# A change to a kernel

A Trainium2 kernel in Tile. Each change is traced through the code before it is run; then its result is given, and at the end why.

## The inputs

From the reference program:

~~~python
D_MODEL = 2048
BATCH = 1
SEQ = 256
DEPTH = 2
GRID_W = 64
N_BRANCH = 4
BRANCH_W = D_MODEL // N_BRANCH
SHORT_CONV = 3
HEAD_DIM = 64
N_Q_HEADS = BRANCH_W // HEAD_DIM
N_KV_HEADS = 2
KV_W = N_KV_HEADS * HEAD_DIM
Q_BLOCK = 128
ROPE_THETA = 10000.0
RWKV_N = 64
RWKV_H = BRANCH_W // RWKV_N
DECAY_LORA = 96
ICLR_LORA = 96
LONG_CONV = 31
RMS_EPS = 1e-6
GN_EPS = 64e-5
LN_EPS = 1e-5
SPLIT_SIZES = (
    BRANCH_W, BRANCH_W, BRANCH_W, BRANCH_W,
    BRANCH_W, KV_W, KV_W, BRANCH_W,
    BRANCH_W, BRANCH_W, BRANCH_W, BRANCH_W,
    BRANCH_W, BRANCH_W, BRANCH_W,
    N_BRANCH * D_MODEL,
)
P_IN = 13 * BRANCH_W + 2 * KV_W + N_BRANCH * D_MODEL
kernel_name = "bidir_parallel_hybrid_conv_gqa_rwkv7_conformer"
_first_inputs = setup_inputs
_narrow_inputs = setup_inputs
~~~

The reference program's inputs, by name, type and shape:

~~~text
x: float32 [1, 256, 2048]
norm_g: float32 [2, 2048]
w_in: float32 [2, 2048, 15104]
b_gate: float32 [2, 4, 2048]
conv_a_w: float32 [2, 3, 512]
q_norm_g: float32 [2, 64]
k_norm_g: float32 [2, 64]
w0: float32 [2, 2, 512]
w_lora_a: float32 [2, 2, 2048, 96]
w_lora_b: float32 [2, 2, 96, 512]
a0: float32 [2, 2, 512]
a_lora_a: float32 [2, 2, 2048, 96]
a_lora_b: float32 [2, 2, 96, 512]
mu_rkv: float32 [2, 2, 3, 512]
k_k: float32 [2, 512]
k_a: float32 [2, 512]
r_k: float32 [2, 8, 64]
gn_g: float32 [2, 512]
gn_b: float32 [2, 512]
dw_w: float32 [2, 31, 512]
dw_b: float32 [2, 512]
ln_g: float32 [2, 512]
ln_b: float32 [2, 512]
w_branch: float32 [2, 4, 512, 2048]
w_out: float32 [2, 2048, 2048]
final_norm_g: float32 [2048]
~~~

## The kernel

This version passes the check below. Parts that the changes do not touch are left out, as marked.

~~~python
import math
from contextlib import ExitStack
import numpy as np
import concourse.bass as bass
import concourse.tile as tile
from concourse import mybir
from concourse._compat import with_exitstack
F32 = mybir.dt.float32
F32R = mybir.dt.float32r
AF = mybir.ActivationFunctionType
ALU = mybir.AluOpType
AX = mybir.AxisListType
PSUM = bass.MemoryType.PSUM
DRAM = bass.MemoryType.DRAM
P = 128
D = 2048
S = 256
DEPTH = 2
W = 512
KT = D // P
NT = W // P
CH = 64
NCH = S // CH
LORA = 96
DECAY = math.exp(-0.5)
PAR = {}
# ... lines 27 to 32 left out
NPAR = _n
CST = {}
# ... lines 35 to 39 left out
NCST = _n
C_A, C_B, C_C, C_D = 0, 2048, 2048 + 1280, 2048 + 1280 + 2048
C_G = 13 * W + 256
def tile_order():
    o = []
    for p in range(NT):
        o.append(("c_k", p, [C_C + W + p * P + i for i in range(P)]))
        o.append(("c_r", p, [C_C + p * P + i for i in range(P)]))
        o.append(("c_v", p, [C_C + 2 * W + p * P + i for i in range(P)]))
    o.append(("k", 0, [C_B + W + i for i in range(P)]))
    o.append(("v", 0, [C_B + W + P + i for i in range(P)]))
    def hp(base, i):
        return [base + i * 64 + j for j in range(64)] + [base + (i + 4) * 64 + j for j in range(64)]
    for i in range(NT):
        o.append(("q", i, hp(C_B, i)))
    for i in range(NT):
        o.append(("b_z", i, hp(C_B + W + 256, i)))
    for i in range(NT):
        o.append(("d_gate", i, [C_D + W + i * P + j for j in range(P)]))
        o.append(("d_val", i, [C_D + i * P + j for j in range(P)]))
    for i in range(NT):
        o.append(("d_z", i, [C_D + 2 * W + i * P + j for j in range(P)]))
    for i in range(NT):
        o.append(("a_cg", i, [C_A + W + i * P + j for j in range(P)]))
        o.append(("a_x", i, [C_A + 2 * W + i * P + j for j in range(P)]))
        o.append(("a_bg", i, [C_A + i * P + j for j in range(P)]))
        o.append(("a_z", i, [C_A + 3 * W + i * P + j for j in range(P)]))
    for i in range(NT):
        o.append(("c_z", i, [C_C + 3 * W + i * P + j for j in range(P)]))
    return o
TILES = tile_order()
BR_ORDER = (0, 1, 3, 2)
def stream_order():
    t = lambda *names: [("B",) + x[:2] for n in names for x in TILES if x[0] in n]
    m = lambda br: [("M", br, g) for g in range(8)]
    return ([("L", j, 0) for j in range(3)] + t(("c_k", "c_r", "c_v"), ("k", "v"), ("q",), ("b_z",), ("a_cg", "a_x", "a_bg", "a_z")) + m(0)
            + t(("d_gate", "d_val"), ("d_z",), ("c_z",)) + m(1) + m(3) + m(2) + [("O", 0, g) for g in range(8)])
STREAM = stream_order()
NCHUNK = sum({"L": 2, "B": 2, "M": 5, "O": 4}[x[0]] for x in STREAM)
class Arena:
    U = 32
    TOP = 5 * 1024 // U
    def __init__(self, ap, words):
        self.ap, self.n = ap, words // self.U
        self.when = np.zeros(self.n, np.int64)
        self.used = np.zeros(self.n, bool)
        self.live = {}
        self.tick = 0
        self.peak = 0
    def get(self, words, keep=False):
        m = -(-words // self.U)
        self.tick += 1
        best = None
        run = 0
        for i in range(self.n):
            run = 0 if self.used[i] else run + 1
            if run >= m:
                j = i - m + 1
                key = j if keep else (j < self.n - self.TOP, int(self.when[j:i + 1].max()) if j >= self.n - self.TOP else 0, -j)
                if best is None or key < best[0]:
                    best = (key, j)
                    if keep:
                        break
        if best is None:
            raise MemoryError(f"arena: {words} words asked, {(~self.used).sum() * self.U} free, live "
                              + str(sorted((v[1] * self.U, v[2]) for v in self.live.values())))
        j = best[1]
        self.used[j:j + m] = True
        self.peak = max(self.peak, int(self.used.sum()) * self.U * 4)
        return j, m
    def put(self, j, m):
        self.tick += 1
        self.used[j:j + m] = False
        self.when[j:j + m] = self.tick
class Side:
    def __init__(self, gen, at):
        self.gen, self.at, self.alive = gen, at, True
class Engine:
    def __init__(self, k, name):
        self.k, self.name, self.real = k, name, getattr(k.tc.nc, name)
    def __getattr__(self, op):
        f = getattr(self.real, op)
        def call(out, *args, **kw):
            k = self.k
            if op == "dma_start":
                k.due = max(k.due, k.now) + k.DMA
            elif self.name == "tensor":
                rhs = kw.get("rhs", args[1])
                n = int(np.prod(out.shape[1:]))
                k.now += n * ((2 if op == "transpose" else 4) if rhs.dtype == F32 else 1) / 2400 + 0.003
                k.due = max(k.due, k.now + 0.2)
            else:
                n = max(int(np.prod(x.shape[1:])) for x in (out,) + args if hasattr(x, "shape"))
                cost = 0.06 + n / 960 if self.name == "vector" else 0.22 + n / 1400
                if self.name in k.clk:
                    start = max(k.clk[self.name], k.now)
                    k.clk[self.name] = start + cost
                    k.due = max(k.due, start) + cost + 0.1
                else:
                    k.due = max(k.due, k.now) + cost
            return f(out, *args, **kw)
        return call
class Clocked:
    def __init__(self, k):
        for n in ("tensor", "vector", "scalar", "gpsimd", "sync"):
            setattr(self, n, Engine(k, n))
class Kern:
    SLACK = 0.6
    LEAD = 3.0
    DMA = 2.5
    SLABS = 10
    ARENA = 474 * 32
    def __init__(self, ctx, tc, io):
        self.tc, self.io = tc, io
        self.now = self.due = 0.0
        self.clk = {"vector": 0.0, "scalar": 0.0}
        self.ring = [0.0] * 4
        self.nc = Clocked(self)
        pool = lambda name, space=None: ctx.enter_context(
            tc.tile_pool(name=name, bufs=1, space=space) if space else tc.tile_pool(name=name, bufs=1))
        self.cst = pool("cst")
        self.wp = pool("wp")
        self.sp = pool("sp")
        self.ps = pool("ps", PSUM)
        self.dr = pool("dr", DRAM)
        self.n = 0
        self.side = []
        self.arena = Arena(self.cst.tile([P, self.ARENA], F32, name="arena"), self.ARENA)
    def a(self, shape, keep=False):
        words = int(np.prod(shape[1:]))
        j, m = self.arena.get(words, keep)
        ap = self.arena.ap[:, j * Arena.U:j * Arena.U + words]
        if len(shape) > 2:
            names = "abcd"[:len(shape) - 1]
            ap = ap.rearrange(f"p ({' '.join(names)}) -> p {' '.join(names)}",
                              **{k: v for k, v in zip(names, shape[1:])})
        self.arena.live[id(ap)] = (ap, m, str(shape), j)
        return ap
    def f(self, *aps):
        for ap in aps:
            _, m, _, j = self.arena.live.pop(id(ap))
            self.arena.put(j, m)
    def slab(self, shape, dt=F32):
        self.n += 1
        return self.sp.tile(shape, dt, tag="slab", bufs=self.SLABS, name=f"slab_{self.n}")
    def scratch(self, shape):
        self.n += 1
        return self.dr.tile(shape, F32, name=f"scratch_{self.n}")
    def a1(self):
        return self.a([P, S])
    def psum(self, tag, bufs):
        self.n += 1
        return self.ps.tile([P, 512], F32, tag=tag, bufs=bufs, name=f"{tag}_{self.n}")
    def pside(self):
        self.ring = self.ring[1:] + [self.now + 1.5]
        return self.psum("sd", 4)
    def add(self, gen):
        e = Side(gen, self.now)
        self.side.append(e)
        return e
    def step(self, e):
        self.due = self.now
        c = next(e.gen, None)
        if c is None:
            e.alive = False
            self.side.remove(e)
        else:
            e.at = self.now + c if c > 0 else self.due + self.SLACK
    def pump(self):
        for e in list(self.side):
            if e.at <= self.now and self.clk["vector"] - self.now < self.LEAD and (
                    self.clk["scalar"] - self.now < self.LEAD) and self.ring[-3] <= self.now:
                self.step(e)
    def drain(self, e):
        t = self.now
        while e.alive:
            self.now += 0.2
            self.pump()
        if self.now > t + 2:
            print(f"layer {self.l}: {e.gen.__name__} late by {self.now - t:.1f}")
    def consts(self):
        nc = self.nc
        self.c = self.cst.tile([P, NCST], F32, name="consts")
        nc.scalar.dma_start(self.c, self.io["cst"])
        k = lambda n, w: self.c[:, CST[n]:CST[n] + w]
        self.ident, self.bdones, self.ones, self.perm = (k(n, P) for n in ("ident", "bdones", "ones", "perm"))
        self.cos, self.sin = k("cos", S), k("sin", S)
        self.mlow, self.mup, self.scan, self.i64 = k("mlow", CH), k("mup", 2 * P), k("scan", S), k("i64", CH)
        self.cen = k("cen", P)
        self.par = []
        for l in range(DEPTH):
            t = self.cst.tile([P, NPAR], F32, name=f"par{l}")
            nc.scalar.dma_start(t, self.io["par"][l])
            self.par.append(t)
        e = self.cst.tile([P, 4], F32, name="eps")
        for i, v in enumerate((1e-6, 64e-5, 1e-5)):
            nc.gpsimd.memset(e[:, i:i + 1], v)
        self.e_rms, self.e_gn, self.e_ln = (e[:, i:i + 1] for i in range(3))
        def zeros(name, shape):
            t = self.cst.tile(shape, F32, name=name)
            nc.gpsimd.memset(t, 0.0)
            return t
        self.kz = zeros("kz", [P, 2, S])
        self.bdA1 = zeros("bdA1", [P, NCH, P])
        self.bdAV = [zeros(f"bdAV{i}", [P, 2, 2, P]) for i in range(2)]
        self.bdBK = [zeros(f"bdBK{i}", [P, 2, 2, P]) for i in range(2)]
        self.bdM = [zeros(f"bdM{i}", [P, 2, P]) for i in range(2)]
        self.bdT = [zeros(f"bdT{i}", [P, NCH, P]) for i in range(2)]
        self.bdX = [zeros(f"bdX{i}", [P, NCH, CH]) for i in range(2)]
        self.bdS = [zeros(f"bdS{i}", [P, P]) for i in range(4)]
        self.nbd = 0
        self.nS = 0
    def pc(self, name, i=0):
        o = PAR[name] + i
        return self.par[self.l][:, o:o + 1]
    def stream(self):
        for l in range(DEPTH):
            for j in range(NCHUNK):
                yield self.io["w"][l, j]
    def wtile(self, tag, bufs, dt=F32):
        self.n += 1
        return self.wp.tile([P, 1024], dt, tag=tag, bufs=bufs, name=f"{tag}_{self.n}")
    def fetch(self):
        nc = self.nc
        src = next(self.src, None)
        if src is None:
            return False
        raw = self.wtile("raw", 3)
        hi = self.wtile("hi", 3, F32R)
        lo = self.wtile("lo", 3, F32R)
        with self.tc.high_priority():
            nc.sync.dma_start(raw, src)
            nc.scalar.activation(hi, raw, AF.Copy)
            nc.vector.tensor_tensor(lo, raw, hi.bitcast(F32), ALU.subtract)
        self.ready.append((hi, lo))
        return True
    def chunk(self):
        while len(self.ready) < 2 and self.fetch():
            pass
        return self.ready.pop(0)
    def passes(self, o, w, c, x, first, last):
        nc = self.nc
        hi, lo = w
        wh, wl = hi[:, c * P:(c + 1) * P], lo[:, c * P:(c + 1) * P]
        xh, xl = x[:, 0, :], x[:, 1, :]
        nc.tensor.matmul(o, wh, xh, start=first, stop=False)
        nc.tensor.matmul(o, wh, xl, start=False, stop=False)
        nc.tensor.matmul(o, wl, xh, start=False, stop=last)
    def tile_b(self, src, o=None):
        o = self.psum("mg", 2)[:, :S] if o is None else o
        for j in range(2):
            w = self.chunk()
            for kk in range(8):
                k = j * 8 + kk
                self.passes(o, w, kk, src[k // 4][:, k % 4], k == 0, k == KT - 1)
                self.pump()
        return o
    def tile_pair(self, src):
        ps = self.psum("mg", 2)
        for j in range(2):
            self.tile_b(src, ps[:, j * S:(j + 1) * S])
        return ps.rearrange("p (j t) -> p j t", j=2)
    def tile_branch(self, y):
        ps = self.psum("mb", 2)
        w = self.chunk()
        for j in range(2):
            for k in range(NT):
                self.passes(ps[:, j * S:(j + 1) * S], w, j * NT + k, y[:, k], k == 0, k == NT - 1)
                self.pump()
        return ps.rearrange("p (j t) -> p j t", j=2)
    def operand(self):
        return self.slab([P, 4, 2, S], F32R)
    def split(self, hi, lo, src, scale=1.0):
        nc = self.nc
        nc.scalar.activation(hi, src, AF.Copy, scale=scale)
        nc.vector.scalar_tensor_tensor(lo, src, scale, hi.bitcast(F32), ALU.mult, ALU.subtract)
    def new_rstd(self, sq):
        nc = self.nc
        ps = self.pside()[:, :S]
        nc.tensor.matmul(ps, self.ones, sq, start=True, stop=True)
        self.rbc = self.a([P, S], True)
        self.rsqrt(ps, 1.0 / D, self.e_rms, self.rbc)
    def first_x(self):
        nc = self.nc
        self.l = 0
        self.xT = [self.operand() for _ in range(4)]
        sq = []
        for g in range(4):
            xt = self.a([P, 4, S])
            nc.scalar.dma_start(xt, self.io["xT"][:, 4 * g:4 * g + 4, :])
            for j in range(4):
                self.split(self.xT[g][:, j, 0, :], self.xT[g][:, j, 1, :], xt[:, j], self.pc("norm_g", 4 * g + j))
            nc.scalar.activation(xt, xt, AF.Square)
            sq.append(xt)
        for g in (1, 2, 3):
            nc.vector.tensor_tensor(sq[0], sq[0], sq[g], ALU.add)
        nc.vector.tensor_tensor(sq[0][:, 0:2], sq[0][:, 0:2], sq[0][:, 2:4], ALU.add)
        nc.vector.tensor_tensor(sq[0][:, 0], sq[0][:, 0], sq[0][:, 1], ALU.add)
        self.new_rstd(sq[0][:, 0])
        self.f(*sq)
    def scaled(self, out, ps):
        self.nc.vector.tensor_tensor(out, ps, self.rbc[:ps.shape[0]], ALU.mult)
    def silu2(self, z):
        nc = self.nc
        s = self.a1()
        nc.scalar.activation(s, z, AF.Tanh, scale=0.5)
        nc.vector.scalar_tensor_tensor(z, s, 1.0, z, ALU.add, ALU.mult)
        self.f(s)
    def finish(self, ys, i, y):
        self.split(ys[:, i, 0, :], ys[:, i, 1, :], y)
    def rsqrt(self, ps, scale, eps, out):
        nc = self.nc
        nc.scalar.activation(out, ps, AF.Ln, scale=scale, bias=eps)
        nc.scalar.activation(out, out, AF.Exp, scale=-0.5)
    def branch_a(self, ys, i, cg, x, bg, z):
        nc = self.nc
        u = self.a([P, S + 2])
        nc.gpsimd.memset(u[:, 0:1], 0.0)
        nc.gpsimd.memset(u[:, S + 1:S + 2], 0.0)
        nc.vector.tensor_tensor(u[:, 1:S + 1], cg, x, ALU.mult)
        self.f(cg, x)
        yield 0.3
        y = self.a1()
        w = [self.pc("conv_a", j * NT + i) for j in range(3)]
        nc.vector.tensor_scalar(y, u[:, 0:S], w[0], None, ALU.mult)
        nc.vector.scalar_tensor_tensor(y, u[:, 1:S + 1], w[1], y, ALU.mult, ALU.add)
        nc.vector.scalar_tensor_tensor(y, u[:, 2:S + 2], w[2], y, ALU.mult, ALU.add)
        self.f(u)
        yield 0.9
        nc.vector.tensor_tensor(y, y, bg, ALU.mult)
        nc.vector.tensor_tensor(y, y, z, ALU.mult)
        self.finish(ys, i, y)
        self.f(bg, z, y)
        yield 1.1
    def head_rstd(self, xs):
# ... lines 375 to 379 left out
        for j in range(0, len(xs), 2):
            n = min(2, len(xs) - j)
            ps = self.pside()[:, :n * S]
            nc.tensor.matmul(ps, self.bdones, out[:, j:j + n].rearrange("p a t -> p (a t)"), start=True, stop=True)
            nc.scalar.activation(out[:, j:j + n], ps.rearrange("p (a t) -> p a t", a=n), AF.Ln,
                                 scale=1.0 / 64, bias=self.e_rms)
            yield 0.3
        nc.scalar.activation(out, out, AF.Exp, scale=-0.5)
        self.rs = out
        yield 0
    def norm_rope(self, x, rs, g, dst):
        nc = self.nc
        xn = self.a1()
        nc.vector.scalar_tensor_tensor(xn, x, g, rs, ALU.mult, ALU.mult)
        yield 0
        ps = self.pside()
        nc.tensor.matmul(ps[:, :S], self.perm, xn, start=True, stop=True)
        t = self.a1()
        nc.vector.tensor_tensor(t, ps[:, :S], self.sin, ALU.mult)
        nc.vector.tensor_tensor(xn, xn, self.cos, ALU.mult)
        for sl, d in dst:
            nc.vector.tensor_tensor(d, t[sl], xn[sl], ALU.add)
        self.f(t, xn)
        yield 0
    def branch_b(self, ys, q, k, v, bz):
        nc = self.nc
        lo, hi = slice(0, 64), slice(64, 128)
        yield from self.head_rstd(q + [k])
        rs = self.rs
        yield from self.norm_rope(k, rs[:, NT], self.pc("kg"), [(lo, self.kz[lo, 0, :]), (hi, self.kz[hi, 1, :])])
        vt = self.a1()
        ps = self.pside()
        for kb in range(2):
            nc.tensor.transpose(ps[:, kb * P:(kb + 1) * P], v[:, kb * P:(kb + 1) * P], self.ident)
        nc.scalar.activation(vt, ps[:, :S], AF.Copy)
        self.f(k, v)
        yield 0
        for i in range(NT):
            qr = self.a1()
            yield from self.norm_rope(q[i], rs[:, i], self.pc("qg"), [(slice(0, P), qr)])
            self.f(q[i])
            pt = self.a([P, 2, 2, S])
            pes = []
            for tb in range(2):
                ps = self.pside()
                nc.tensor.matmul(ps, qr[:, tb * P:(tb + 1) * P], self.kz.rearrange("p a t -> p (a t)"),
                                 start=True, stop=True)
                ps2 = ps.rearrange("p (a t) -> p a t", a=2)
                st = self.a([P, 6])
                nc.vector.tensor_reduce(st[:, 0:2], ps2, AX.X, ALU.max)
                nc.vector.tensor_scalar(st[:, 2:4], st[:, 0:2], -0.125, None, ALU.mult)
                pe = self.a([P, 2, S])
                for h in range(2):
                    nc.scalar.activation(pe[:, h], ps2[:, h], AF.Exp, scale=0.125, bias=st[:, 2 + h:3 + h],
                                         accum_out=st[:, 4 + h:5 + h])
                yield 0.5
# ... lines 436 to 463 left out
    def conv_d(self, acc, i, u):
        nc = self.nc
        w = lambda j: self.pc("dw_w", j * NT + i)
        a = acc[:, i]
        nc.vector.tensor_scalar(a, u[:, 0:S], w(0), self.dwb2[:, i:i + 1], ALU.mult, ALU.add)
        for j in range(1, 31):
            nc.vector.scalar_tensor_tensor(a, u[:, j:j + S], w(j), a, ALU.mult, ALU.add)
            if j % 3 == 0:
                yield 0.9
        self.f(u)
    def branch_d(self, ys, acc, convs, dz):
        nc = self.nc
        for g in convs:
            yield from g
        yield 0
        ps = self.pside()
# ... lines 480 to 503 left out
    def rwkv(self, rkv, tl, cz):
        nc = self.nc
        lo, hi = slice(0, 64), slice(64, 128)
        v4 = lambda x: x.rearrange("p (c t) -> p c t", c=NCH)
        ysum = self.a([P, NT, S], True)
        l = self.l
        for d in range(2):
            kb = self.slab([P, NT, NCH, 2, CH])
            rd = self.slab([P, NT, NCH, P])
            gs = self.slab([P, NT, NCH, P])
            av2 = self.slab([P, 2, NT, S])
            al, vv = av2[:, 0], av2[:, 1]
            scr = self.scratch([P, NT * NCH, CH])
            flip = lambda x: x[:, ::-1] if d else x
            for p0 in range(0, NT, 2):
                pp = slice(p0, p0 + 2)
                v5 = lambda x: x.rearrange("p a (c t) -> p a c t", c=NCH)
                lbs = []
                for i in range(2):
                    lb = self.a([P, 2, P])
                    nc.gpsimd.dma_start(lb[:LORA], self.io["lorab"][l, d, :, :, (p0 + i) * P:(p0 + i + 1) * P])
                    lbs.append(lb)
                yield 0.3
                r2, k2 = self.a([P, 2, S]), self.a([P, 2, S])
                v2 = vv[:, pp]
                for i in range(2):
                    for j, m in enumerate((r2, k2, v2)):
                        u = rkv[j][:, p0 + i]
                        cur = u[:, S:0:-1] if d else u[:, 1:S + 1]
                        prv = u[:, S + 1:1:-1] if d else u[:, 0:S]
                        o = (d * 3 + j) * NT + p0 + i
                        df = self.a1()
                        nc.scalar.activation(df, prv, AF.Copy, scale=self.pc("mu", o))
                        nc.vector.scalar_tensor_tensor(m[:, i], cur, self.omu[:, o:o + 1], df, ALU.mult, ALU.add)
                        self.f(df)
                    yield 1.0
                sg, ai = self.a([P, 2, S]), self.a([P, 2, S])
                rs = self.a([P, 2, S])
                for i in range(2):
                    nc.scalar.activation(rs[:, i], k2[:, i], AF.Square, scale=self.pc("k_k", p0 + i))
                yield 0
                for i in range(2):
                    p, lb = p0 + i, lbs[i]
                    ps = self.pside()
                    for j in range(2):
                        nc.tensor.matmul(ps[:, j * S:(j + 1) * S], lb[:LORA, j], tl[j][d][:LORA], start=True, stop=True)
                    self.f(lb)
                    nc.scalar.activation(flip(sg[:, i]), ps[:, :S], AF.Tanh, scale=0.5, bias=self.w0h[:, d * NT + p:d * NT + p + 1])
                    nc.scalar.activation(flip(ai[:, i]), ps[:, S:], AF.Tanh, scale=0.5, bias=self.a0h[:, d * NT + p:d * NT + p + 1])
                    yield 0.8
                ps = self.pside()
                nc.tensor.matmul(ps, self.bdones, rs.rearrange("p a t -> p (a t)"), start=True, stop=True)
                nc.vector.tensor_scalar(rs, ps.rearrange("p (a t) -> p a t", a=2), 1e-24, None, ALU.max)
                nc.scalar.activation(rs, rs, AF.Ln)
                nc.scalar.activation(rs, rs, AF.Exp, scale=-0.5)
                yield 0.8
                nc.vector.tensor_scalar(sg, sg, 0.5, 0.5, ALU.mult, ALU.add)
                for i in range(2):
                    nc.vector.tensor_tensor_scan(sg[:, i], self.scan, sg[:, i], 0.0, ALU.mult, ALU.add)
                pi = self.a([P, 2, NCH, CH + 1])
                nc.gpsimd.memset(pi[:, :, :, 0:1], 1.0)
                nc.scalar.activation(pi[:, :, :, 1:], v5(sg), AF.Exp, scale=-DECAY)
                pv = self.a([P, 2, S])
                nc.scalar.activation(pv, sg, AF.Exp, scale=DECAY)
                self.f(sg)
                yield 1.0
                for i in range(2):
                    nc.vector.scalar_tensor_tensor(rs[:, i], k2[:, i], self.pc("k_k", p0 + i), rs[:, i], ALU.mult, ALU.mult)
                yield 0.6
                nc.vector.scalar_tensor_tensor(v5(al[:, pp]), v5(rs), -1.0, pi[:, :, :, :CH], ALU.mult, ALU.mult)
                nc.vector.scalar_tensor_tensor(rs, ai, 1.0, rs, ALU.add, ALU.mult)
                yield 1.0
                nc.vector.scalar_tensor_tensor(kb[:, pp, :, 1], v5(rs), 0.5, v5(pv), ALU.mult, ALU.mult)
                self.f(rs)
                for i in range(2):
# ... lines 579 to 581 left out
                self.f(k2)
                nc.vector.tensor_tensor(kb[:, pp, :, 0], v5(ai), v5(pv), ALU.mult)
                self.f(pv)
                yield 1.0
                nc.vector.tensor_tensor(rd[:, pp, :, 0:CH], v5(r2), pi[:, :, :, 1:], ALU.mult)
# ... lines 587 to 595 left out
                ps = self.pside()
                nc.tensor.matmul(ps, self.bdones, r2.rearrange("p a t -> p (a t)"), start=True, stop=True)
                ps2 = ps.rearrange("p (a t) -> p a t", a=2)
                if d == 0:
                    nc.vector.tensor_tensor(ysum[:, pp], ps2, v2, ALU.mult)
                else:
                    nc.vector.tensor_tensor(r2, ps2, v2, ALU.mult)
                    nc.vector.tensor_tensor(ysum[:, pp], ysum[:, pp], r2[:, :, ::-1], ALU.add)
                self.f(r2)
                for p in (p0, p0 + 1):
# ... lines 606 to 611 left out
                    for c in range(NCH):
                        nc.tensor.matmul(ps4[:, c], bd[:, c], kb[:, p, c].rearrange("p a t -> p (a t)"),
                                         start=True, stop=True)
                    nc.vector.tensor_tensor(gs[:, p, :, 0:CH], ps4[:, :, 0:CH],
                                            self.mlow[:, None, :].to_broadcast([P, NCH, CH]), ALU.mult)
                    nc.scalar.activation(gs[:, p, :, CH:], ps4[:, :, CH:], AF.Copy)
                    nc.gpsimd.dma_start(scr[:, p * NCH:(p + 1) * NCH], gs[:, p, :, CH:])
                    yield 0.8
            self.f(tl[0][d], tl[1][d])
            if d == 1:
                self.f(*rkv)
            yield 4.0
            mb = self.a([P, 32, 32])
            for h in range(2):
                for b in range(2):
                    q0, r0 = (h * 2 + b) * 16, h * 64 + b * 32
                    nc.gpsimd.dma_start(mb[q0:q0 + 16], scr[r0:r0 + 32, :, b * 32:b * 32 + 32].rearrange("r n c -> n r c"))
            xi = self.a([P, 32, 32])
            nc.gpsimd.memset(xi[:64], 0.0)
            nc.gpsimd.memset(xi[:64].rearrange("p a b -> p (a b)")[:, ::33], 1.0)
            yield 6.0
            for j in range(31):
# ... lines 634 to 638 left out
                self.f(tm)
                yield 0.5
            self.f(mb)
            xt = self.a([P, 32, 32])
            nc.vector.tensor_copy(xt[:64], xi[:64].rearrange("p r c -> p c r"))
            scr2 = self.scratch([2, 64, 32, 32])
            nc.gpsimd.dma_start(scr2[0], xi[:64])
            nc.gpsimd.dma_start(scr2[1], xt[:64])
            self.f(xi, xt)
            yield 4.0
            tb = [self.add(self.inverse(d, p, gs, scr2)) for p in range(2)]
            out = []
            pre = self.add(self.chunks(0, out, al, vv, kb, gs, rd))
            if d == 1:
                ys = self.operand()
            for p in range(NT):
                if p % 2 == 0:
                    y2 = self.a([P, 2, S])
                y = y2[:, p % 2]
                s0 = None
                while tb[p].alive:
                    yield 0.3
                bdt = self.bdT[p % 2]
                for half in range(2):
                    while pre.alive:
                        yield 0.3
                    qq, avt, mk, w = out.pop()
# ... lines 666 to 669 left out
                    def mm2(lhs, rhs, c0=0):
                        ps = self.pside()
                        for c in range(c0, 2):
                            a, b = cols[c]
                            nc.tensor.matmul(ps[:, a:b], lhs(c), rhs[:, a:b], start=True, stop=True)
                        return ps
                    j3 = self.a([P, w])
                    nc.scalar.activation(j3, mm2(lambda c: bdt[:, 2 * half + c], qq[:, 0])[:, :w], AF.Copy)
                    yield 0
                    h0 = P if first else 0
                    hs = self.a([P, w])
                    ps = mm2(lambda c: avt[:, 2 + c - first], j3, int(first))
                    nc.vector.tensor_tensor(hs[:, h0:], ps[:, h0:w],
                                            rd[:, p, 2 * half:2 * half + 2].rearrange("p c n -> p (c n)")[:, h0:w], ALU.add)
# ... lines 684 to 687 left out
                    for c in range(2):
                        a, b = cols[c]
                        ps = self.pside()
                        nc.tensor.matmul(ps[:, :b - a], avt[:, c], ls[:, a:b], start=True, stop=s0 is None)
                        if s0 is not None:
                            nc.tensor.matmul(ps[:, :b - a], s0, hs[:, a:b], start=False, stop=True)
                            self.f(s0)
                        t0 = P * half + CH * c
# ... lines 696 to 711 left out
                if p % 2 == 0:
                    continue
                sq = self.a([P, 2, S])
                nc.scalar.activation(sq, y2, AF.Square)
                yield 0
                ps = self.pside()
                nc.tensor.matmul(ps, self.bdones, sq.rearrange("p a t -> p (a t)"), start=True, stop=True)
                self.rsqrt(ps.rearrange("p (a t) -> p a t", a=2), 1.0 / 64, self.e_gn, sq)
                yield 0
# ... lines 721 to 735 left out
    def inverse(self, d, p, gs, scr):
        nc = self.nc
        t, xt = self.bdT[p % 2], self.bdX[p % 2]
        x1, w1 = self.a([P, NCH, 2, 32]), self.a([P, NCH, 2, 32])
        for h in range(2):
            for b in range(2):
                q0, r0 = (h * 2 + b) * 16 + p * NCH, h * 64 + b * 32
                nc.gpsimd.dma_start(t[r0:r0 + 32, :, r0:r0 + 32], scr[0, q0:q0 + NCH].rearrange("n r c -> r n c"))
            q0 = h * 32 + p * NCH
            nc.gpsimd.dma_start(x1[:32, :, h], scr[0, q0:q0 + NCH].rearrange("n r c -> r n c"))
            nc.gpsimd.dma_start(xt[h * 64 + 32:h * 64 + 64, :, h * 32:h * 32 + 32],
                                scr[1, q0 + 16:q0 + 16 + NCH].rearrange("n r c -> r n c"))
        yield 6.0
        ps = self.pside()[:32, :S].rearrange("p (c n) -> p c n", c=NCH)
        for c in range(NCH):
            nc.tensor.matmul(ps[:, c], gs[:, p, c, CH:CH + 32], xt[:, c], start=True, stop=True)
        nc.scalar.activation(w1[:32].rearrange("p c h n -> p c (h n)"), ps, AF.Copy)
        yield 0
        ps = self.pside()[:64, :S].rearrange("p (c n) -> p c n", c=NCH)
        for c in range(NCH):
            nc.tensor.matmul(ps[:, c], w1[:32, c].rearrange("p h n -> p (h n)"), x1[:32, c].rearrange("p h n -> p (h n)"),
                             start=True, stop=True)
        for h in range(2):
            nc.scalar.activation(t[h * 64 + 32:h * 64 + 64, :, h * 64:h * 64 + 32],
                                 ps[h * 32:h * 32 + 32, :, h * 32:h * 32 + 32], AF.Copy)
        self.f(x1, w1)
        yield 0
    def chunks(self, n, out, al, vv, kb, gs, rd):
        nc = self.nc
        lo, hi = slice(0, 64), slice(64, 128)
        p, half = n // 2, n % 2
        w = P + CH if half else 2 * P
        cols = [(0, P), (P, w)]
        cs2 = slice(2 * half, 2 * half + 2)
        ts = slice(P * half, P * half + P)
        b = self.nbd % 2
        self.nbd += 1
        av, bk, mk = self.bdAV[b], self.bdBK[b], self.bdM[b]
        v2c = lambda x: x.rearrange("p (c t) -> p c t", c=2)
        for j, s in ((0, 1), (1, 0)):
            nc.scalar.activation(bk[lo, j, :, 0:CH], kb[lo, p, cs2, s], AF.Copy)
            nc.scalar.activation(bk[hi, j, :, CH:], kb[hi, p, cs2, s], AF.Copy)
        yield 0.6
        for j, src in ((0, al), (1, vv)):
            nc.scalar.activation(av[lo, j, :, 0:CH], v2c(src[lo, p, ts]), AF.Copy)
            nc.scalar.activation(av[hi, j, :, CH:], v2c(src[hi, p, ts]), AF.Copy)
        yield 0.6
        nc.scalar.activation(mk[lo, :, 0:CH], gs[lo, p, cs2, 0:CH], AF.Copy)
        nc.scalar.activation(mk[hi, :, CH:], gs[hi, p, cs2, 0:CH], AF.Copy)
        yield 0
        ps = self.pside()
        ps2 = ps.rearrange("p (a n) -> p a n", a=2)
        for j in range(2):
            for c in range(2):
                a, e = cols[c]
                nc.tensor.matmul(ps2[:, j, a:e], bk[:, j, c], rd[:, p, 2 * half + c, :e - a], start=True, stop=True)
        qq = self.a([P, 2, w])
        nc.vector.tensor_tensor(qq, ps2[:, :, :w], self.mup[:, None, :w].to_broadcast([P, 2, w]), ALU.mult)
        yield 0.3
        ps = self.pside()
        for c in range(2):
            nc.tensor.matmul(ps[:, c * P:(c + 1) * P], av[:, 1, c], self.cen, start=True, stop=True)
        m = 2
        for c in range(1 - half, 2):
            nc.tensor.transpose(ps[:, m * P:(m + 1) * P], av[:, 0, c], self.ident)
            m += 1
        avt = self.a([P, m, P])
        nc.scalar.activation(avt, ps[:, :m * P].rearrange("p (a n) -> p a n", a=m), AF.Copy)
        out.append((qq, avt, mk, w))
        yield 0
    def layer(self, l):
        nc, io = self.nc, self.io
        self.l = l
        par = lambda n, w: self.par[l][:, PAR[n]:PAR[n] + w]
        self.n += 1
        dv = self.cst.tile([P, 24 + 8 + 8 + 4 + 4 + 4], F32, name=f"derived{l}")
        self.omu, self.w0h, self.a0h, self.kah, self.dwb2, self.gnb2 = (
            dv[:, a:b] for a, b in ((0, 24), (24, 32), (32, 40), (40, 44), (44, 48), (48, 52)))
        bg = self.cst.tile([P, 4 * KT], F32, name=f"b_gate{l}")
        nc.vector.tensor_scalar(bg, par("b_gate", 4 * KT), 0.5, None, ALU.mult)
        self.bgh, self.fng = bg, par("fng", KT)
        nc.vector.tensor_scalar(self.omu, par("mu", 24), -1.0, 1.0, ALU.mult, ALU.add)
        for o, n, w, f in ((self.w0h, "w0", 8, 0.5), (self.a0h, "a0", 8, 0.5), (self.kah, "k_a", 4, 0.5),
                           (self.dwb2, "dw_b", 4, 2.0), (self.gnb2, "gn_b", 4, 2.0)):
            nc.vector.tensor_scalar(o, par(n, w), f, None, ALU.mult)
        lt = [self.a([P, S], True) for _ in range(4)]
        tl = [[lt[0], lt[1]], [lt[3], lt[2]]]
        rkv = [self.a([P, NT, S + 2], True) for _ in range(3)]
        for u in rkv:
            nc.gpsimd.memset(u[:, :, 0:1], 0.0)
            nc.gpsimd.memset(u[:, :, S + 1:S + 2], 0.0)
        self.ys = [None] * 4
        got = {}
        gens = [[] for _ in range(4)]
        acc = [None] * 8
        mT = []
        for kind, a, i in STREAM:
            if kind == "L":
                ps = self.tile_b(self.xT)
                self.scaled(lt[a], ps)
                nc.gpsimd.dma_start(lt[3][a * (P - LORA):(a + 1) * (P - LORA)], lt[a][LORA:])
                if a < 2:
                    nc.scalar.activation(lt[a][:LORA], lt[a][:LORA], AF.Tanh)
            elif kind == "B":
                self.tile_in(a, i, self.tile_b(self.xT), got, gens, rkv, tl)
            elif kind == "M":
                if i == 0:
                    for g in gens[a]:
                        self.drain(g)
                self.merge(l, a, i, acc, mT)
        self.f(self.rbc)
        self.project(l, mT)
    def tile_in(self, name, i, ps, got, gens, rkv, tl):
        nc = self.nc
        if name in ("c_r", "c_k", "c_v"):
            self.scaled(rkv["rkv".index(name[2])][:, i, 1:S + 1], ps)
            if (name, i) == ("c_v", NT - 1):
                self.cz = []
                gens[2].append(self.add(self.rwkv(rkv, tl, self.cz)))
            return
        t = self.a([P, S], name[0] != "a")
        self.scaled(t, ps)
        got[name, i] = t
        every = lambda n: [got.pop((n, j)) for j in range(NT)]
        if name in ("a_z", "b_z"):
            self.silu2(t)
        if name == "d_gate":
            nc.scalar.activation(t, t, AF.Tanh, scale=0.5)
        elif name == "d_val":
            if i == 0:
                self.dacc = self.a([P, NT, S], True)
                self.convs = []
            u = self.a([P, S + 30])
            nc.gpsimd.memset(u[:, 0:15], 0.0)
            nc.gpsimd.memset(u[:, S + 15:], 0.0)
            nc.vector.scalar_tensor_tensor(u[:, 15:S + 15], got["d_gate", i], 1.0, t, ALU.add, ALU.mult)
            self.f(t, got.pop(("d_gate", i)))
            del got["d_val", i]
            self.convs.append(self.conv_d(self.dacc, i, u))
            if i == 0:
                self.dz = []
                self.ys[3] = self.operand()
                gens[3].append(self.add(self.branch_d(self.ys[3], self.dacc, self.convs, self.dz)))
        elif name == "d_z":
            self.silu2(t)
            self.dz.append(t)
        elif name == "c_z":
            self.silu2(t)
            self.cz.append(t)
        elif name == "b_z" and i == NT - 1:
            self.ys[1] = self.operand()
            gens[1].append(self.add(self.branch_b(self.ys[1], every("q"), got.pop(("k", 0)), got.pop(("v", 0)),
                                                  every("b_z"))))
        elif name == "a_z":
            if i == 0:
                self.ys[0] = self.operand()
            gens[0].append(self.add(self.branch_a(self.ys[0], i, *(got.pop((n, i)) for n in
                                                                     ("a_cg", "a_x", "a_bg", "a_z")))))
    def merge(self, l, br, g, acc, mT):
        nc = self.nc
        first, last = br == BR_ORDER[0], br == BR_ORDER[-1]
        ps = self.tile_pair(self.xT)
        z = self.a([P, 2, S])
        nc.vector.tensor_tensor(z, ps, self.rbc[:, None, :].to_broadcast([P, 2, S]), ALU.mult)
        for j in range(2):
            o = br * KT + 2 * g + j
            nc.scalar.activation(z[:, j], z[:, j], AF.Tanh, scale=0.5, bias=self.bgh[:, o:o + 1])
        psb = self.tile_branch(self.ys[br])
        if first:
            acc[g] = self.a([P, 2, S], True)
            nc.vector.scalar_tensor_tensor(acc[g], z, 1.0, psb, ALU.add, ALU.mult)
        else:
            nc.vector.scalar_tensor_tensor(z, z, 1.0, psb, ALU.add, ALU.mult)
            nc.vector.tensor_tensor(acc[g], acc[g], z, ALU.add)
        self.f(z)
        if last:
            if g % 2 == 0:
                mT.append(self.operand())
            m, j = mT[-1], g % 2 * 2
            self.split(m[:, j:j + 2, 0, :], m[:, j:j + 2, 1, :], acc[g], 0.25)
            self.f(acc[g])
    def project(self, l, mT):
        nc, io = self.nc, self.io
        last = l == DEPTH - 1
        src = io["xT"] if l == 0 else self.x1
        if not last:
            self.x1 = self.dr.tile([P, KT, S], F32, name=f"x{l}")
            self.l = l + 1
        xT, xs, sq = [], [], None
        for g in range(8):
            kk = slice(2 * g, 2 * g + 2)
            xr = self.a([P, 2, S], last)
            nc.sync.dma_start(xr, src[:, kk])
            ps = self.tile_pair(mT)
            nc.vector.tensor_tensor(xr, ps, xr, ALU.add)
            s = self.a([P, 2, S])
            nc.scalar.activation(s, xr, AF.Square)
            if g == 0:
                sq = s
            else:
                nc.vector.tensor_tensor(sq, sq, s, ALU.add)
                self.f(s)
            xs.append(xr)
            if last:
                for j in range(2):
                    nc.scalar.activation(xr[:, j], xr[:, j], AF.Copy, scale=self.fng[:, 2 * g + j:2 * g + j + 1])
                continue
            nc.sync.dma_start(self.x1[:, kk], xr)
            if g % 2 == 0:
                xT.append(self.operand())
            for j in range(2):
                k = 2 * g + j
                self.split(xT[-1][:, k % 4, 0, :], xT[-1][:, k % 4, 1, :], xr[:, j], self.pc("norm_g", k))
            self.f(xr)
        nc.vector.tensor_tensor(sq[:, 0], sq[:, 0], sq[:, 1], ALU.add)
        self.new_rstd(sq[:, 0])
        self.f(sq)
        self.xT = xT
        if not last:
            return
        for g in range(8):
            nc.vector.tensor_tensor(xs[g], xs[g], self.rbc[:, None, :].to_broadcast([P, 2, S]), ALU.mult)
            (nc.sync if g % 2 else nc.scalar).dma_start(io["out"][:, 2 * g:2 * g + 2], xs[g])
    def run(self):
        self.src = self.stream()
        self.ready = []
        self.consts()
        self.first_x()
        with self.tc.manual_schedule(engines={mybir.EngineType.PE}):
            for l in range(DEPTH):
                self.layer(l)
@with_exitstack
def build(ctx: ExitStack, tc: tile.TileContext, io):
    Kern(ctx, tc, io).run()
def constants():
    c = np.zeros((P, NCST), np.float32)
    def put(name, a):
        c[:, CST[name]:CST[name] + a.shape[1]] = a
# ... lines 974 to 983 left out
    for m in range(P):
        b = m % 32
        if b < 16:
            perm[m + 16, m] = -1.0
        else:
            perm[m - 16, m] = 1.0
        ang[m] = (row if (m % 64) < 32 else col) * inv[b % 16]
    put("perm", perm)
    put("cos", np.cos(ang))
# ... lines 993 to 998 left out
    put("i64", ((i % 64)[:, None] == j[None, :]) * 1.0)
    return c
def pack(inp):
    f = {k: np.asarray(v) for k, v in inp.items()}
    w_in = f["w_in"]
    par = np.empty((DEPTH, P, NPAR), np.float32)
    def put(l, name, a):
        a = a.reshape(-1, P)
        par[l, :, PAR[name]:PAR[name] + a.shape[0]] = a.T
# ... lines 1008 to 1022 left out
    def tiles(mat):
        n = mat.shape[1] // P
        return mat.reshape(2, 8, P, n, P).transpose(3, 0, 2, 1, 4).reshape(2 * n, P, 1024)
    for l in range(DEPTH):
        n = 0
        wl, al = f["w_lora_a"][l], f["a_lora_a"][l]
        R = P - LORA
        lora = [np.concatenate([m, al[0][:, j * R:(j + 1) * R]], 1) for j, m in enumerate((wl[0], wl[1], al[1]))]
        for kind, a, g in STREAM:
# ... lines 1032 to 1038 left out
            elif kind == "M":
                c0 = C_G + a * D + g * 256
                w[l, n:n + 4] = tiles(w_in[l][:, c0:c0 + 256])
                wb = f["w_branch"][l, a][:, c]
                wb = wb[permb] if a == 1 else wb
                w[l, n + 4] = wb.reshape(NT, P, 2, P).transpose(1, 2, 0, 3).reshape(P, 1024)
                n += 5
# ... lines 1046 to 1059 left out
def kernel(**inputs):
# ... lines 1061 to 1065 left out
    io = {k: nc.dram_tensor(k, v.shape, mybir.dt.from_np(v.dtype), kind="ExternalInput").ap() for k, v in arrays.items()}
    io["out"] = nc.dram_tensor("out_0_dram", (P, KT, S), F32, kind="ExternalOutput").ap()
# ... lines 1068 to 1073 left out
~~~

## The check

Each version is built for the chip and then run in the instruction-level simulator with its race detector on. The run must end, and the outputs must be finite and agree with the reference within bounds. A version can fail by a data race, a semaphore race, a deadlock, NaN or inf, wrong values, a read of memory that it has not written, or a refusal by the build. The simulator fills memory that was never written with NaN and refuses most reads of bytes that still belong to an earlier tile. Tile gives a tile its slot at its first write; tiles of one tag take their slots in the order in which the code first writes them, while other ready work may be reordered; a deadlock over slots is found when the kernel is built.

## Change 1, to the kernel above

~~~diff
--- before.py
+++ after.py
@@ -68,6 +68,7 @@
         o.append(("c_z", i, [C_C + 3 * W + i * P + j for j in range(P)]))
     return o
 TILES = tile_order()
+PE, DVE, ACT = mybir.EngineType.PE, mybir.EngineType.DVE, mybir.EngineType.Activation
 BR_ORDER = (0, 1, 3, 2)
 def stream_order():
     t = lambda *names: [("B",) + x[:2] for n in names for x in TILES if x[0] in n]
@@ -78,7 +79,7 @@
 NCHUNK = sum({"L": 2, "B": 2, "M": 5, "O": 4}[x[0]] for x in STREAM)
 class Arena:
     U = 32
-    TOP = 5 * 1024 // U
+    RECENT = 6
     def __init__(self, ap, words):
         self.ap, self.n = ap, words // self.U
         self.when = np.zeros(self.n, np.int64)
@@ -86,27 +87,37 @@
         self.live = {}
         self.tick = 0
         self.peak = 0
-    def get(self, words, keep=False):
+    def get(self, words, keep=False, take=True):
         m = -(-words // self.U)
         self.tick += 1
         best = None
-        run = 0
-        for i in range(self.n):
-            run = 0 if self.used[i] else run + 1
-            if run >= m:
-                j = i - m + 1
-                key = j if keep else (j < self.n - self.TOP, int(self.when[j:i + 1].max()) if j >= self.n - self.TOP else 0, -j)
+        i = 0
+        while i < self.n:
+            if self.used[i]:
+                i += 1
+                continue
+            e = i
+            while e < self.n and not self.used[e]:
+                e += 1
+            if e - i >= m:
+                j = i if keep else e - m
+                key = i if keep else (int(self.when[j:e].max()) > self.tick - self.RECENT, e - i - m, -i)
                 if best is None or key < best[0]:
                     best = (key, j)
-                    if keep:
-                        break
+            i = e
         if best is None:
+            if not take:
+                return False
             raise MemoryError(f"arena: {words} words asked, {(~self.used).sum() * self.U} free, live "
                               + str(sorted((v[1] * self.U, v[2]) for v in self.live.values())))
         j = best[1]
+        if not take:
+            return True
         self.used[j:j + m] = True
         self.peak = max(self.peak, int(self.used.sum()) * self.U * 4)
         return j, m
+    def free(self):
+        return int((~self.used).sum()) * self.U
     def put(self, j, m):
         self.tick += 1
         self.used[j:j + m] = False
@@ -114,6 +125,7 @@
 class Side:
     def __init__(self, gen, at):
         self.gen, self.at, self.alive = gen, at, True
+        self.want = self.net = 0
 class Engine:
     def __init__(self, k, name):
         self.k, self.name, self.real = k, name, getattr(k.tc.nc, name)
@@ -132,6 +144,10 @@
                 n = max(int(np.prod(x.shape[1:])) for x in (out,) + args if hasattr(x, "shape"))
                 cost = 0.06 + n / 960 if self.name == "vector" else 0.22 + n / 1400
                 if self.name in k.clk:
+                    fn = args[1] if op == "activation" else None
+                    if fn in (AF.Ln, AF.Exp, AF.Tanh) and (fn == AF.Ln) != k.ln:
+                        k.ln = fn == AF.Ln
+                        cost += 1.3
                     start = max(k.clk[self.name], k.now)
                     k.clk[self.name] = start + cost
                     k.due = max(k.due, start) + cost + 0.1
@@ -154,6 +170,7 @@
         self.now = self.due = 0.0
         self.clk = {"vector": 0.0, "scalar": 0.0}
         self.ring = [0.0] * 4
+        self.ln = False
         self.nc = Clocked(self)
         pool = lambda name, space=None: ctx.enter_context(
             tc.tile_pool(name=name, bufs=1, space=space) if space else tc.tile_pool(name=name, bufs=1))
@@ -164,10 +181,18 @@
         self.dr = pool("dr", DRAM)
         self.n = 0
         self.side = []
+        self.cur = None
         self.arena = Arena(self.cst.tile([P, self.ARENA], F32, name="arena"), self.ARENA)
     def a(self, shape, keep=False):
         words = int(np.prod(shape[1:]))
+        if keep:
+            t = self.now
+            while not self.arena.get(words, keep, False) and self.now < t + 50:
+                self.now += 0.2
+                self.pump()
         j, m = self.arena.get(words, keep)
+        if self.cur:
+            self.cur.net += m * Arena.U
         ap = self.arena.ap[:, j * Arena.U:j * Arena.U + words]
         if len(shape) > 2:
             names = "abcd"[:len(shape) - 1]
@@ -175,10 +200,18 @@
                               **{k: v for k, v in zip(names, shape[1:])})
         self.arena.live[id(ap)] = (ap, m, str(shape), j)
         return ap
+    def room(self, words):
+        e = self.cur
+        e.want, e.net = 0, 0
+        while self.arena.free() < words + 640 + sum(max(0, x.want - x.net) for x in self.side):
+            yield 0.4
+        e.want = words
     def f(self, *aps):
         for ap in aps:
             _, m, _, j = self.arena.live.pop(id(ap))
             self.arena.put(j, m)
+            if self.cur:
+                self.cur.net -= m * Arena.U
     def slab(self, shape, dt=F32):
         self.n += 1
         return self.sp.tile(shape, dt, tag="slab", bufs=self.SLABS, name=f"slab_{self.n}")
@@ -199,7 +232,9 @@
         return e
     def step(self, e):
         self.due = self.now
+        self.cur = e
         c = next(e.gen, None)
+        self.cur = None
         if c is None:
             e.alive = False
             self.side.remove(e)
@@ -213,6 +248,9 @@
     def drain(self, e):
         t = self.now
         while e.alive:
+            if self.now > t + 300:
+                raise RuntimeError(f"{e.gen.__name__} is stuck: {self.arena.free()} words free, "
+                                   f"{[(x.gen.__name__, x.want, x.net, x.at) for x in self.side]}")
             self.now += 0.2
             self.pump()
         if self.now > t + 2:
@@ -353,6 +391,7 @@
         nc.scalar.activation(out, out, AF.Exp, scale=-0.5)
     def branch_a(self, ys, i, cg, x, bg, z):
         nc = self.nc
+        yield from self.room(800)
         u = self.a([P, S + 2])
         nc.gpsimd.memset(u[:, 0:1], 0.0)
         nc.gpsimd.memset(u[:, S + 1:S + 2], 0.0)
@@ -415,6 +454,7 @@
         self.f(k, v)
         yield 0
         for i in range(NT):
+            yield from self.room(2900)
             qr = self.a1()
             yield from self.norm_rope(q[i], rs[:, i], self.pc("qg"), [(slice(0, P), qr)])
             self.f(q[i])
@@ -518,6 +558,7 @@
             for p0 in range(0, NT, 2):
                 pp = slice(p0, p0 + 2)
                 v5 = lambda x: x.rearrange("p a (c t) -> p a c t", c=NCH)
+                yield from self.room(3300)
                 lbs = []
                 for i in range(2):
                     lb = self.a([P, 2, P])
@@ -563,9 +604,8 @@
                 pi = self.a([P, 2, NCH, CH + 1])
                 nc.gpsimd.memset(pi[:, :, :, 0:1], 1.0)
                 nc.scalar.activation(pi[:, :, :, 1:], v5(sg), AF.Exp, scale=-DECAY)
-                pv = self.a([P, 2, S])
+                pv = sg
                 nc.scalar.activation(pv, sg, AF.Exp, scale=DECAY)
-                self.f(sg)
                 yield 1.0
                 for i in range(2):
                     nc.vector.scalar_tensor_tensor(rs[:, i], k2[:, i], self.pc("k_k", p0 + i), rs[:, i], ALU.mult, ALU.mult)
@@ -620,7 +660,9 @@
             self.f(tl[0][d], tl[1][d])
             if d == 1:
                 self.f(*rkv)
+            self.cur.want = 0
             yield 4.0
+            yield from self.room(2400)
             mb = self.a([P, 32, 32])
             for h in range(2):
                 for b in range(2):
@@ -645,11 +687,14 @@
             nc.gpsimd.dma_start(scr2[0], xi[:64])
             nc.gpsimd.dma_start(scr2[1], xt[:64])
             self.f(xi, xt)
+            self.cur.want = 0
             yield 4.0
             tb = [self.add(self.inverse(d, p, gs, scr2)) for p in range(2)]
             out = []
             pre = self.add(self.chunks(0, out, al, vv, kb, gs, rd))
             if d == 1:
+                while self.merged < 2:
+                    yield 0.5
                 ys = self.operand()
             for p in range(NT):
                 if p % 2 == 0:
@@ -775,7 +820,7 @@
         for j, s in ((0, 1), (1, 0)):
             nc.scalar.activation(bk[lo, j, :, 0:CH], kb[lo, p, cs2, s], AF.Copy)
             nc.scalar.activation(bk[hi, j, :, CH:], kb[hi, p, cs2, s], AF.Copy)
-        yield 0.6
+        yield from self.room(1100)
         for j, src in ((0, al), (1, vv)):
             nc.scalar.activation(av[lo, j, :, 0:CH], v2c(src[lo, p, ts]), AF.Copy)
             nc.scalar.activation(av[hi, j, :, CH:], v2c(src[hi, p, ts]), AF.Copy)
@@ -825,6 +870,7 @@
             nc.gpsimd.memset(u[:, :, 0:1], 0.0)
             nc.gpsimd.memset(u[:, :, S + 1:S + 2], 0.0)
         self.ys = [None] * 4
+        self.merged = 0
         got = {}
         gens = [[] for _ in range(4)]
         acc = [None] * 8
@@ -843,6 +889,7 @@
                     for g in gens[a]:
                         self.drain(g)
                 self.merge(l, a, i, acc, mT)
+                self.merged += i == 7
         self.f(self.rbc)
         self.project(l, mT)
     def tile_in(self, name, i, ps, got, gens, rkv, tl):
@@ -961,7 +1008,7 @@
         self.ready = []
         self.consts()
         self.first_x()
-        with self.tc.manual_schedule(engines={mybir.EngineType.PE}):
+        with self.tc.manual_schedule(engines={PE, DVE, ACT}):
             for l in range(DEPTH):
                 self.layer(l)
 @with_exitstack
~~~

### Trace

1. The hunks in order.
 - `PE, DVE, ACT` name three engine types.
 - `Arena`: `TOP` goes and `RECENT = 6` comes. `get` becomes best fit from the end of a free run and gains `take=False`. `free()` is added.
 - `Side` gains `want` and `net`.
 - `Engine` adds 1.3 to its own clock on a table switch, through `k.ln`.
 - `a(keep=True)` may call `pump` before it takes space. `room`, `f` and `step` do accounting through `self.cur`.
 - `drain` raises after 300 model microseconds.
 - `room(...)` enters `branch_a`, `branch_b`, `rwkv` (twice) and `chunks`.
 - `pv = sg` makes an exp run in place.
 - `rwkv` waits for `self.merged < 2` to end before `ys = self.operand()` (tag `slab`, 10 slots).
 - `manual_schedule` now covers PE, DVE and ACT.

2. Arena placement. For keep, `j = i` is the start of a free run. Otherwise `j = e - m`, within the run because `e - i >= m`. `self.used[j:j + m] = True` marks exactly the m units, and the view is `j*32 : j*32+words` with `words <= m*32`. Can two live views overlap? Every unit from i to e-1 has been found unused, so they cannot. The key is an integer in one mode and a tuple in the other, never mixed in one call. With `take=False` nothing is marked. Reuse after `put` writes the same arena tile, so Tile tracks the old readers against the new writer by access.

3. Does new placement expose unwritten bytes? `lb[:LORA]`, `x1[:32]`, `w1[:32]` and `xi[:64]` are read only over rows that were written. `hs[:, h0:]` is written from P when `first`; `hs[:, a:b]` is read in the printed matmul only if `s0 is not None`. `lt[3]` gets rows 0-31, 32-63 and 64-95 from three DMAs, and is read over `[:LORA]` = 96 rows. `pi[:, :, :, 0:1]` is memset and `1:` is written by ACT. The printed coverage does not depend on which arena offset was given. Lines 436 to 463 and 696 to 711 are left out.

4. `pv = sg`. ACT first reads sg into `pi[:, :, :, 1:]` with scale -DECAY. Then `activation(pv, sg, AF.Exp, scale=DECAY)` replaces sg by its exp, element on element with the same pattern. Does anyone want the old sum afterwards? The printed readers use `v5(pv)` in `kb[..., 1]` and `kb[..., 0]`, and both want exp(+). `self.f(sg)` is removed while `self.f(pv)` stays, so `live.pop(id(ap))` runs once for that object. The scan on DVE precedes the exps in code, and Tile supplies its wait. Closed.

5. `self.cur`. `step` sets it around `next(e.gen)`, and `yield from self.room(...)` runs within that step, so `e = self.cur` is the right side. Could it be None at `self.cur.want = 0`? Only a nested `pump` clears it, and the only nested one is in `a(keep=True)`. In `rwkv` that is `ysum`, taken before the first yield. It loops only if 1024 words are not free as a run. Held then are rbc 256, lt 1024 and rkv 3 x 1056 = 3168 (1032 words rounds up to 33 units), 4448 of 15168, with no other branch started. The space exists, so no nested pump occurs there in either layer. Calls from `tile_in` and `merge` come with `cur` None.

6. Pumping inside main-line allocations. In `tile_in`, `t = self.a(..., keep)` may emit side work while `ps` of tag `mg` waits for its reader. Side work uses tag `sd`, so it claims no `mg` slot. In `merge`, `acc[g]` pumps between `psb` and its reader; `psb` is tag `mb`, likewise separate. PSUM holds 2 + 2 + 4 = 8 banks, unchanged.

7. Three engines in code order: can a slot wait close a cycle? A cycle needs a first write whose slot is freed only by an instruction later in code order. Take `sd`, four slots: does a side hold a tile across a yield with its reader after it? In `norm_rope` the reader `t` is in the same step; in `branch_b` reduce and exps come before `yield 0.5`; in `chunks` both ps tiles are read before their yields; in `inverse` the copies precede `yield 0`; in `rwkv` the two Tanh calls precede `yield 0.8`, and `mm2` is read at once. At most a few tiles are open at any code point. `branch_d` is mostly unseen.

8. Weight tiles, three slots each of raw, hi, lo. `chunk` fills `ready` to 2 and pops one. First trip: chunks 0 and 1 are fetched and 0 is used. Second trip: chunk 2 takes the third slot and 1 is used. Third trip: chunk 3 needs slot 0, whose matmuls are all earlier in code. The same holds at the last trip, where `fetch` returns False. `high_priority` on the ACT and DVE writes is not needed for any slot to free.

9. Slabs, ten slots, in code order. xT takes 4 and `rwkv` d=0 takes 4 (kb, rd, gs, av2), making 8. ys[1] and ys[0] make 10. M 0 finishes ys[0] before `d_gate`, and `branch_d` with ys[3] is created after that: still 10. The d=1 slabs replace the d=0 ones, whose readers (`inverse`, `chunks`, the half loop) run before the generator reaches d=1.

10. Then ys[2]. Without a wait, ys[1], ys[3] and ys[2] with 8 others would be 11, a possible cycle under code order. `while self.merged < 2: yield 0.5` holds it until M 0 and M 1 each passed `i == 7`. At that point: 4 + 4 + ys[3] + ys[2] = 10. Does this wait block M 1? M 1 drains only `branch_b`, which waits on no rwkv result. M 3 drains `branch_d`, and the M 2 drain meets `merged` = 3. `merged` is reset in each layer.

11. End of layer. At M 2 `rwkv` is drained, so xT 4 + ys[2] + up to 4 mT = 9. In `project`: mT 4 + new xT 4 = 8. Layer 1's rwkv slabs follow with mT finished. No eleventh slab is found.

12. Arena waits as a build risk. `room(3300)` and `room(2900)` need that plus 640 free beyond other wants. In M 0, acc grows to 4096, and with rbc 256, lt and rkv 4192 and ysum 1024 that is 9568, leaving 5600. If `branch_b` still held q, bz and rs (over 3000), its 3540 would not fit. It starts before 16 `a_*` tiles of 48 matmuls each, about 5 model microseconds apiece or over 80 in all, so it has time to shed that. Keep requests wait up to 50 and then raise. The exact total depends on model time and unseen lines; no printed line shows it running out.

13. The `Engine` hook. `call(out, *args)` on activation has args = (input, func), so `args[1]` exists in every printed call. `k.ln` is set before `Clocked`. It alters only the pacing.

14. Weighing. Values are unchanged and dependencies remain Tile's. The riskiest new access is the first write of ys[2] under in-order DVE and ACT; `while self.merged < 2` closes it. What remains is an arena refusal or a hidden psum hold, neither shown. The forecast is a pass, with a build-time deadlock or lack of room as the residual risks.

Verdict before the run: it passes the check (chance of passing: 74 in 100).

### Result

The version passed the check.

## Why change 1 passed

A near version deadlocked:

~~~text
DeadlockException: Deadlock detected!
Tile raw_871_7868 (needed by I-7871, InstDMACopy from kernel.py::140) is waiting for a slot of tag 'raw' of pool 'wp' (bufs=3); all of that tag's slots are held by raw_851_7722, raw_859_7781, raw_867_7835.
Tile slab_653_5876 (needed by I-7688, InstActivation from kernel.py::140) is waiting for a slot of tag 'slab' of pool 'sp' (bufs=10); all of that tag's slots are held by slab_1_112, slab_200_1886, slab_2_113, slab_3_114, slab_475_4171, slab_476_4172, slab_477_4173, slab_478_4174, slab_4_115, slab_591_5263.
If the tiles on a line above must be live at the same time, raise bufs= for their tag or give some of them another tag.
[cut]
~~~

From that version to this one (the hunks that bear on the fault; 15 others are left out):

~~~diff
--- before.py
+++ after.py
@@ -621,5 +661,7 @@
             if d == 1:
                 self.f(*rkv)
+            self.cur.want = 0
             yield 4.0
+            yield from self.room(2400)
             mb = self.a([P, 32, 32])
             for h in range(2):
@@ -646,4 +688,5 @@
             nc.gpsimd.dma_start(scr2[1], xt[:64])
             self.f(xi, xt)
+            self.cur.want = 0
             yield 4.0
             tb = [self.add(self.inverse(d, p, gs, scr2)) for p in range(2)]
@@ -651,4 +694,6 @@
             pre = self.add(self.chunks(0, out, al, vv, kb, gs, rd))
             if d == 1:
+                while self.merged < 2:
+                    yield 0.5
                 ys = self.operand()
             for p in range(NT):
@@ -826,4 +871,5 @@
             nc.gpsimd.memset(u[:, :, S + 1:S + 2], 0.0)
         self.ys = [None] * 4
+        self.merged = 0
         got = {}
         gens = [[] for _ in range(4)]
@@ -844,4 +890,5 @@
                         self.drain(g)
                 self.merge(l, a, i, acc, mT)
+                self.merged += i == 7
         self.f(self.rbc)
         self.project(l, mT)
@@ -962,5 +1009,5 @@
         self.consts()
         self.first_x()
-        with self.tc.manual_schedule(engines={mybir.EngineType.PE, mybir.EngineType.DVE, mybir.EngineType.Activation}):
+        with self.tc.manual_schedule(engines={PE, DVE, ACT}):
             for l in range(DEPTH):
                 self.layer(l)
~~~

The riskiest place is the first write of `ys = self.operand()` for d=1 in `rwkv`, with DVE and ACT now held to code order. The tag `slab` has `SLABS = 10`. The four xT operands, the four d=1 slabs (`kb`, `rd`, `gs`, `av2`), `ys[1]` and `ys[3]` fill it. `ys[1]` is freed only after the M 1 matmuls. `while self.merged < 2: yield 0.5` delays the new operand until M 0 and M 1 are emitted, so its count is 4 + 4 + `ys[3]` + `ys[2]` = 10.

The near version already ordered PE, DVE and ACT but had no such wait. In its message `slab_653_5876`, wanted by an InstActivation, waits on exactly ten holders: `slab_1` to `slab_4`, `slab_475` to `slab_478`, `slab_200` and `slab_591`. These are likely xT, the d=1 set, `ys[1]` and `ys[3]`. The blocked activation keeps later `hi` activations behind it, so the `raw` tiles are not consumed and M 1 gets no weights; hence the second line, `raw_871_7868`. In the passing kernel before the change only PE was ordered, so weight splits could be scheduled past the blocked write. The deciding rule, a slot at first write with fixed engine order, comes from the check's text, the code and the message.

On a chip. No chip run of this version is shown, and a pass in the simulator leaves that open.

The trace in hindsight. The forecast was right. Step 10 decided it: eleven slabs without the wait, ten with it, which matches the ten holders in the message. Step 10 leaves one coupling untested: M 1 drains `branch_b`, whose `room(2900)` depends on other sides' `want`; `self.cur.want = 0` before the spin keeps the `rwkv` side from reserving space there. Step 12 rested on model time and unseen lines, and step 7 on the unseen part of `branch_d`; the pass settles both for this build. Steps 3 and 5 also touch left-out lines.

To carry over. When more engines are pinned to code order, count the live tiles of each tag at every first write, and check that each needed slot is freed by instructions earlier in that order.
